# A change to a kernel

A Trainium2 kernel in Tile. Each change is traced through the code before it is run; then its result is given, and at the end why.

## The inputs

From the reference program:

~~~python
D_MODEL = 1024
BATCH = 1
SEQ = 1024
DEPTH = 2
GRID_W = 64
CTX_LEN = 256
EPS = 1e-6
HEAD_DIM = 64
ROPE_BASE = 10000.0
HG_HEADS = 4
HG_DK = 64
HG_DV = 64
HG_QK = HG_HEADS * HG_DK
HG_WIDTH = HG_HEADS * HG_DV
HG_CHUNK = 16
ATT_HEADS = 8
ATT_KV_HEADS = 2
ATT_GROUP = ATT_HEADS // ATT_KV_HEADS
ATT_WIDTH = ATT_HEADS * HEAD_DIM
ATT_KV_WIDTH = ATT_KV_HEADS * HEAD_DIM
WINDOW = 128
ATT_BLOCK = 128
LRU_WIDTH = 256
LRU_BLOCKS = 4
LRU_BLOCK = LRU_WIDTH // LRU_BLOCKS
LRU_C = 8.0
LRU_CONV = 4
LRU_CONV_LEFT = 2
D_FF = 2816
FFN_CONV = 3
MIX_WIDTH = HG_WIDTH + ATT_WIDTH + LRU_WIDTH
IN_SPLITS = (HG_QK, HG_QK, HG_QK, HG_WIDTH, HG_WIDTH, ATT_WIDTH, ATT_KV_WIDTH, ATT_KV_WIDTH, LRU_WIDTH, LRU_WIDTH)
IN_WIDTH = sum(IN_SPLITS)
kernel_name = 'hybrid_hgrn2_swa_rglru_dit_block'
_drawn_inputs = setup_inputs
def setup_inputs(seed: int = 0) -> dict:
    key = jax.random.key(seed)
    ks = jax.random.split(key, 26)
    f32 = jnp.float32
    def nrm(k, shape, scale):
        return jax.random.normal(k, shape, f32) * scale
    d = D_MODEL
    u = jax.random.uniform(ks[18], (DEPTH, 2, LRU_WIDTH), f32, 0.9, 0.999)
    a_base = u ** (1.0 / LRU_C)
    return {
        'x': nrm(ks[0], (BATCH, SEQ, d), 1.0),
        'c': nrm(ks[1], (BATCH, d), 1.0),
        'ctx': nrm(ks[2], (BATCH, CTX_LEN, d), 1.0),
        'c_ctx': nrm(ks[3], (d,), 1.0),
        'ada_w': nrm(ks[4], (DEPTH, d, 6 * d), 0.5 * d ** -0.5),
        'ada_b': nrm(ks[5], (DEPTH, 6 * d), 0.01),
        'norm_mix_g': 1.0 + nrm(ks[6], (DEPTH, d), 0.1),
        'norm_ffn_g': 1.0 + nrm(ks[7], (DEPTH, d), 0.1),
        'w_in': nrm(ks[8], (DEPTH, d, IN_WIDTH), d ** -0.5),
        'hg_lb_raw': 1.0 + nrm(ks[9], (DEPTH, HG_QK), 0.5),
        'hg_norm_g': 1.0 + nrm(ks[10], (DEPTH, HG_WIDTH), 0.1),
        'att_sink': nrm(ks[11], (DEPTH, ATT_HEADS), 0.5),
        'lru_conv_w': nrm(ks[12], (DEPTH, LRU_CONV, LRU_WIDTH), LRU_CONV ** -0.5),
        'lru_conv_b': nrm(ks[13], (DEPTH, LRU_WIDTH), 0.01),
        'lru_w_r': nrm(ks[14], (DEPTH, 2, LRU_BLOCKS, LRU_BLOCK, LRU_BLOCK), LRU_BLOCK ** -0.5),
        'lru_b_r': nrm(ks[15], (DEPTH, 2, LRU_WIDTH), 0.01),
        'lru_w_i': nrm(ks[16], (DEPTH, 2, LRU_BLOCKS, LRU_BLOCK, LRU_BLOCK), LRU_BLOCK ** -0.5),
        'lru_b_i': nrm(ks[17], (DEPTH, 2, LRU_WIDTH), 0.01),
        'lru_lambda': jnp.log(a_base) - jnp.log1p(-a_base),
        'w_out': nrm(ks[19], (DEPTH, MIX_WIDTH, d), MIX_WIDTH ** -0.5),
        'ffn_w_up': nrm(ks[20], (DEPTH, d, 2 * D_FF), d ** -0.5),
        'ffn_conv_w': nrm(ks[21], (DEPTH, FFN_CONV, 2 * D_FF), FFN_CONV ** -0.5),
        'ffn_conv_b': nrm(ks[22], (DEPTH, 2 * D_FF), 0.01),
        'ffn_w_down': nrm(ks[23], (DEPTH, D_FF, d), D_FF ** -0.5),
        'final_norm_g': 1.0 + nrm(ks[24], (d,), 0.1),
    }
def setup_inputs(seed=0):
    import zlib
    import numpy as np
    out = dict(_drawn_inputs(seed))
    spreads = {}
    factors = {'hg_lb_raw': 8.0,
     'hg_norm_g': 4.181,
     'att_sink': 22.424,
     'lru_conv_b': 3.281,
     'lru_b_r': 64.0,
     'lru_b_i': 39.556,
     'ffn_conv_b': 8.0}
    for name, (base, spread) in spreads.items():
        noise = np.random.default_rng([zlib.crc32(name.encode()), seed]).standard_normal(out[name].shape)
        drawn = base * np.exp(spread * noise) if base else spread * noise
        out[name] = jnp.asarray(drawn.astype(out[name].dtype))
    for name, factor in factors.items():
        out[name] = (out[name] * factor).astype(out[name].dtype)
    return out
~~~

## The kernel

This version passes the check below. Parts that the changes do not touch are left out, as marked.

~~~python
from contextlib import ExitStack
import numpy as np
import concourse.bass as bass
import concourse.tile as tile
from concourse import mybir
from concourse._compat import with_exitstack
F32 = mybir.dt.float32
F32R = mybir.dt.float32r
BF16 = mybir.dt.bfloat16
U8 = mybir.dt.uint8
AF = mybir.ActivationFunctionType
ALU = mybir.AluOpType
PSUM = bass.MemoryType.PSUM
DRAM = bass.MemoryType.DRAM
P = 128
D = 1024
KT = 8
T = 1024
C = 256
TT = T + C
DEPTH = 2
EPS = 1e-6
DFF = 2816
NF = DFF // P
INW = 2816
O_Q, O_FF, O_FB, O_I, O_G = 0, 256, 512, 768, 1024
O_AQ, O_AK, O_AV, O_LX, O_LY = 1280, 1792, 1920, 2048, 2304
N4, N2, N1 = 33, 8, 25
def _consts():
    ident = np.eye(P, dtype=np.float32)
    ones = np.full((P, P), 1.0 / D, np.float32)
    blk = np.kron(np.eye(2, dtype=np.float32), np.full((64, 64), 1.0 / 64, np.float32))
# ... lines 33 to 39 left out
    diag = np.tile(s[:, None] == t[None, :], (1, 2)).astype(np.float32)
    i = np.arange(P)
    band = np.stack([np.where(i[None, :] >= i[:, None], 0.0, 1e30),
                     np.where(i[None, :] <= i[:, None], 0.0, 1e30)], 1).astype(np.float32)
    cf = np.concatenate([ident, ones, blk, rot, diag, band.reshape(P, 256)], 1).astype(np.float32)
    lv = np.stack([((s[:, None] // m) ^ 1) == (t[None, :] // m) for m in (1, 2, 4, 8, 16, 32)], 1)
    lv = np.tile(lv, (1, 1, 2)).astype(np.float32)
    inv = (np.float32(10000.0) ** (-np.arange(16, dtype=np.float32) / np.float32(16))).astype(np.float32)
    r = np.repeat(np.arange(T // 64, dtype=np.float32), 64)
    col = np.tile(np.arange(64, dtype=np.float32), T // 64)
    ang = np.concatenate([r[:, None] * inv, col[:, None] * inv], 1).astype(np.float32)
    ang = np.tile(ang, (1, 4)).T.astype(np.float64)
    cs = np.stack([np.cos(ang), np.sin(ang)], 1).astype(np.float32)
    return {"cf": cf, "lv": lv, "cs": np.ascontiguousarray(cs)}
PE_ENGINE = mybir.EngineType.PE
ACT_ENGINE = mybir.EngineType.Activation
POOL_ENGINE = mybir.EngineType.Pool
SP_ENGINE = mybir.EngineType.SP
LN_EXP = "natural_log_exp_and_others"
class InOrder:
    def __init__(self, tc, engine):
        self.tc, self.engine, self.last = tc, engine, None
    def __enter__(self):
        self.n0 = len(self.tc.nc.cur_bb.bb.instructions)
    def __exit__(self, *a):
        dep = mybir.DependencyInfo(mybir.DependencyClass.NoSync, mybir.DependencyReason.DATA)
        for i in self.tc.nc.cur_bb.bb.instructions[self.n0:]:
            if i.engine == self.engine:
                if self.last is not None:
                    self.tc.add_manual_dep(i, self.last, dep, reason="order")
                self.last = i.name
@with_exitstack
def tile_dit(ctx: ExitStack, tc: tile.TileContext, x, c, ctxt, c_ctx, ada_w, ada_b, norm_mix_g, norm_ffn_g,
             w_in, hg_lb_raw, hg_norm_g, att_sink, lru_conv_w, lru_conv_b, lru_w_r, lru_b_r, lru_w_i,
             lru_b_i, lru_lambda, w_out, ffn_w_up, ffn_conv_w, ffn_conv_b, ffn_w_down, final_norm_g,
             cf, lv, cs, out, dbg=None):
    nc = tc.nc
    V, S, G, PE = nc.vector, nc.scalar, nc.gpsimd, nc.tensor
    mult, add, sub = ALU.mult, ALU.add, ALU.subtract
    const = ctx.enter_context(tc.tile_pool(name="const", bufs=1))
    gp = ctx.enter_context(tc.tile_pool(name="gp", bufs=1))
    pp = ctx.enter_context(tc.tile_pool(name="pp", bufs=2, space=PSUM))
    dp = ctx.enter_context(tc.tile_pool(name="dp", bufs=1, space=DRAM))
    def ps(name):
        return pp.tile([P, 1024], F32, tag="a", name=name, bufs=2)
    def pb1(name):
        return pp.tile([P, 512], F32, tag="b", name=name, bufs=4)
    def L(name, dt=F32):
        return gp.tile([P, 1024], dt, tag="h4", name=name, bufs=N4)
    def H2(name, dt=F32):
        return gp.tile([P, 512], dt, tag="h2", name=name, bufs=N2)
    def X(name, dt=F32):
        return gp.tile([P, C], dt, tag="h1", name=name, bufs=N1)
    def wtile(tag, name, dt, bufs=2):
        return gp.tile([P, 1024], dt, tag=tag, name=name, bufs=bufs)
    def tiny(name, shape, bufs):
        return gp.tile(shape, F32, tag=name, name=name, bufs=bufs)
    def tap(name, ap):
        if dbg is not None and name in dbg:
            G.dma_start(out=dbg[name], in_=ap)
    cft = const.tile([P, 896], F32, name="cft")
    nc.sync.dma_start(out=cft, in_=cf)
    ident, ones, blk, rot = (cft[:, i * P:(i + 1) * P] for i in range(4))
    diag = cft[:, 512:640]
    lvt = const.tile([P, 6, P], U8, name="lvt")
    lvf = L("lvf")[:, 0:768].rearrange("p (a b) -> p a b", a=6)
    nc.sync.dma_start(out=lvf, in_=lv)
    V.tensor_copy(out=lvt, in_=lvf)
    bft = const.tile([P, 3, P], BF16, name="bft")
    S.copy(out=bft[:, 0, :], in_=ident)
    S.copy(out=bft[:, 1:3, :], in_=cft[:, 640:896].rearrange("p (a b) -> p a b", a=2))
    identb = bft[:, 0, :]
    sink = const.tile([P, DEPTH, 8], F32, name="sink")
    nc.sync.dma_start(out=sink, in_=att_sink.partition_broadcast(P))
    nsink = const.tile([P, DEPTH, 8], F32, name="nsink")
    S.mul(out=nsink, in_=sink, mul=-1.0)
    rows = {}
    def pack(items):
        n = sum(a.shape[0] for _, a in items)
        rt = H2("rt")[:, 0:P]
        o = 0
        for _, a in items:
            nc.sync.dma_start(out=rt[o:o + a.shape[0], :], in_=a)
            o += a.shape[0]
        p_ = pb1("rps")
        PE.transpose(out=p_[:, 0:n], in_=rt[0:n, :], identity=ident[0:n, 0:n])
        ct = const.tile([P, n], F32, name="col_" + items[0][0])
        V.tensor_copy(out=ct, in_=p_[:, 0:n])
        o = 0
        for nm, a in items:
            rows[nm] = ct[:, o:o + a.shape[0]]
            o += a.shape[0]
    def rv(a, s_):
        return a.rearrange(s_, p=P)
    pack([("c", rv(c, "b (k p) -> (b k) p")), ("cc", rv(c_ctx, "(k p) -> k p")),
          ("ada_b", rv(ada_b, "l (k p) -> (l k) p")), ("nm", rv(norm_mix_g, "l (k p) -> (l k) p"))])
    cl = const.tile([P, KT, 32], F32, name="cl")
    G.memset(cl, 0.0)
    S.activation(out=cl[:, :, 0], in_=rows["c"], func=AF.Silu)
    S.activation(out=cl[:, :, 1], in_=rows["cc"], func=AF.Silu)
    mod = [const.tile([P, 48, 2], F32, name=f"mod{l}") for l in range(DEPTH)]
    def ada_gen(l, t, al, order=None):
        pt = pb1("ada")
        for k in range(KT):
            for hf in range(2):
                wr = al()
                c0 = t * 2048 + hf * 1024
                with order or ExitStack():
                    nc.sync.dma_start(out=wr, in_=ada_w[l, k * P:(k + 1) * P, c0:c0 + 1024])
                for j in range(2):
                    q = 2 * hf + j
                    PE.matmul(out=pt[32 * q:32 * q + 32, 0:512], lhsT=cl[:, k, :], rhs=wr[:, j * 512:(j + 1) * 512],
                              start=(k == 0), stop=(k == KT - 1), tile_position=(0, 32 * q))
                if not (k == KT - 1 and hf == 1):
                    yield
        ev = H2("adaev")
        S.copy(out=ev, in_=pt[:, 0:512])
        pt = pb1("adat")
        for q4 in range(4):
            PE.transpose(out=pt[:, q4 * P:(q4 + 1) * P], in_=ev[:, q4 * P:(q4 + 1) * P], identity=ident)
        src = pt.rearrange("p (q j r) -> p j q r", q=4, j=4)[:, :, :, 0:2]
        b = rows["ada_b"][:, l * 48 + t * 16:l * 48 + t * 16 + 16]
        m_ = mod[l][:, t * 16:(t + 1) * 16, :].rearrange("p (j q) s -> p j q s", j=4)
        V.tensor_tensor(out=m_, in0=src,
                        in1=b.rearrange("p (j q) -> p j q", j=4).unsqueeze(3).to_broadcast([P, 4, 4, 2]), op=add)
        yield
    acol = {}
    def ada_fin(l, which):
        g = rows["nm"] if which == 0 else rows["nf"]
        a = const.tile([P, 2, KT], F32, name=f"acol{l}{which}")
        b0 = 8 + 24 * which
        for s_ in range(2):
            V.scalar_tensor_tensor(out=a[:, s_, :], in0=mod[l][:, b0:b0 + 8, s_], scalar=1.0,
                                   in1=g[:, l * 8:l * 8 + 8], op0=add, op1=mult)
        acol[l, which] = a
    epsc = const.tile([P, 1], F32, name="epsc")
    G.memset(epsc, EPS)
    def rsqrt(o, tmp, v, order):
        with order:
            S.preload_act_table_set(LN_EXP)
            S.activation(out=o, in_=v, func=AF.Ln, bias=epsc)
            S.activation(out=o, in_=o, func=AF.Exp, scale=-0.5)
        S.activation(out=tmp, in_=o, func=AF.Square)
        V.scalar_tensor_tensor(out=tmp, in0=v, scalar=EPS, in1=tmp, op0=add, op1=mult)
        V.tensor_scalar(out=tmp, in0=tmp, scalar1=-0.5, scalar2=1.5, op0=mult, op1=add)
        V.tensor_tensor(out=o, in0=o, in1=tmp, op=mult)
    def rms(ms, n):
        s_, o, t = (ms[:, i, 0:n] for i in range(3))
        with InOrder(tc, ACT_ENGINE):
            S.preload_act_table_set(LN_EXP)
            S.activation(out=o, in_=s_, func=AF.Ln, scale=1.0 / D, bias=epsc)
            S.activation(out=o, in_=o, func=AF.Exp, scale=-0.5)
        V.tensor_scalar(out=s_, in0=s_, scalar1=1.0 / D, scalar2=EPS, op0=mult, op1=add)
        V.tensor_tensor(out=t, in0=o, in1=o, op=mult)
        V.tensor_tensor(out=t, in0=t, in1=s_, op=mult)
        V.tensor_scalar(out=t, in0=t, scalar1=-0.5, scalar2=1.5, op0=mult, op1=add)
        V.tensor_tensor(out=o, in0=o, in1=t, op=mult)
    def rstd_of(xs, n):
        pm = pb1("pm")
        order = InOrder(tc, ACT_ENGINE)
        for k2 in range(4):
            sq = L("sq").rearrange("p (i n) -> p i n", i=2)[:, :, 0:n]
            for i in range(2):
                with order:
                    S.activation(out=sq[:, i, :], in_=xs[2 * k2 + i], func=AF.Square)
            V.tensor_tensor(out=sq[:, 0, :], in0=sq[:, 0, :], in1=sq[:, 1, :], op=add)
            PE.matmul(out=pm[:, 0:n], lhsT=ones, rhs=sq[:, 0, :], start=(k2 == 0), stop=(k2 == 3))
        rs = H2("rs")[:, 0:n]
        r2 = H2("r2")[:, 0:n]
        rsqrt(rs, r2, pm[:, 0:n], order)
        return rs
    def norm_block(xs, hi, lo, sl, l, which, s_):
        w = sl.stop - sl.start
        rs = []
        def step(k):
            A_ = acol[l, which][:, s_, k:k + 1]
            B_ = mod[l][:, 24 * which + k, s_:s_ + 1]
            hm = H2("hm")[:, 0:w]
            V.scalar_tensor_tensor(out=hm, in0=xs[k][:, sl], scalar=A_, in1=rs[0], op0=mult, op1=mult)
            S.activation(out=hi[k][:, sl], in_=hm, func=AF.Identity, bias=B_)
            V.scalar_tensor_tensor(out=lo[k][:, sl], in0=hm, scalar=B_, in1=hi[k][:, sl].bitcast(F32), op0=add, op1=sub)
        return [lambda: rs.append(rstd_of([a[:, sl] for a in xs], w))] + [lambda k=k: step(k) for k in range(KT)]
    def run(steps, n=1000):
        while n > 0 and steps:
            steps.pop(0)()
            n -= 1
    B0, B1, BC = slice(0, 512), slice(512, 1024), slice(0, C)
    def new_h(mk, pre):
        return [mk(f"{pre}h{k}", F32R) for k in range(KT)], [mk(f"{pre}l{k}", F32R) for k in range(KT)]
    def split(hi, lo, raw):
        S.copy(out=hi, in_=raw)
        V.tensor_tensor(out=lo, in0=raw, in1=hi.bitcast(F32), op=sub)
    def k8(t_):
        return t_.rearrange("p (k f) -> p k f", k=KT)
    def load_w(*srcs, ring="wr"):
        raw = wtile(ring, "wr", F32, 1)
        for ks, psl, fs, a in srcs:
            nc.sync.dma_start(out=k8(raw)[psl, ks, fs], in_=a)
        hi = wtile("wh", "wh", F32R)
        lo = wtile("wl", "wl", F32R)
        split(hi, lo, raw)
        return [k8(hi)[:, k, :] for k in range(KT)], [k8(lo)[:, k, :] for k in range(KT)]
    ALL = slice(None)
    def w_cols(w2, c0, n=P):
        return w2[:, c0:c0 + n].rearrange("(k p) f -> p k f", p=P)
    def mm3(o, wh, wl, hh, hl):
        nk = len(wh)
        for k in range(nk):
            for pi in range(3):
                PE.matmul(out=o, lhsT=wl[k] if pi == 2 else wh[k], rhs=hl[k] if pi == 1 else hh[k],
                          start=(k == 0 and pi == 0), stop=(k == nk - 1 and pi == 2))
    def cut(h, sl):
        return [a[:, sl] for a in h[0]], [a[:, sl] for a in h[1]]
    xpark = [dp.tile([P, KT, T], F32, name=f"xpark{i}") for i in range(DEPTH)]
    cpark = dp.tile([P, KT, C], F32, name="cpark")
    adas = []
    def ada_step(n):
        while n > 0 and adas:
            try:
                next(adas[0])
                n -= 1
            except StopIteration:
                adas.pop(0)
    order = InOrder(tc, SP_ENGINE)
    xl = [L(f"x{k}") for k in range(KT)]
    xc = [X(f"xc{k}") for k in range(KT)]
    xn = [L(f"n{k}") for k in range(KT)]
    xnc = [X(f"nc{k}") for k in range(KT)]
    rts = []
    for r in range(TT // P):
        rts.append(L("ld"))
        with order:
            nc.sync.dma_start(out=rts[r], in_=x[0, r * P:(r + 1) * P, :] if r < T // P else ctxt[0, (r - 8) * P:(r - 7) * P, :])
    for r0, n, xs, ns in ((0, 4, xl, xn), (4, 4, xl, xn), (8, 2, xc, xnc)):
        sl = slice(0, 256) if r0 == 8 else slice(r0 * P, (r0 + n) * P)
        ms = tiny("xst", [P, 3, 4], 3)
        def transposed(dst):
            for k in range(KT):
                pt = pb1("xt")
                for r in range(n):
                    PE.transpose(out=pt[:, r * P:(r + 1) * P], in_=rts[r0 + r][:, k * P:(k + 1) * P], identity=ident)
                (S.copy if k % 2 else V.tensor_copy)(out=dst[k][:, sl], in_=pt[:, 0:n * P])
        for r in range(n):
            jk = L("jk")
            S.activation(out=jk, in_=rts[r0 + r], func=AF.Square, accum_out=ms[:, 0, r:r + 1])
        transposed(xs)
        rms(ms, n)
        for r in range(n):
            V.tensor_scalar(out=rts[r0 + r], in0=rts[r0 + r], scalar1=ms[:, 1, r:r + 1], scalar2=None, op0=mult)
        transposed(ns)
    for _ in ada_gen(0, 0, lambda: L("aw"), order):
        pass
    ada_fin(0, 0)
    aring = [["wd"], 0]
    def ada_tile():
        aring[1] += 1
        return wtile(aring[0][aring[1] % len(aring[0])], "aw", F32, 1)
    adas += [ada_gen(l_, t_, ada_tile) for l_, t_ in ((0, 1), (0, 2), (1, 0), (1, 1), (1, 2))]
    hl, hc = new_h(L, "h"), new_h(X, "c")
    for xs, h, sl, s_ in ((xn, hl, B0, 0), (xn, hl, B1, 0), (xnc, hc, BC, 1)):
        for k in range(KT):
            A_, B_, a = acol[0, 0][:, s_, k:k + 1], mod[0][:, k, s_:s_ + 1], xs[k][:, sl]
            S.activation(out=h[0][k][:, sl], in_=a, func=AF.Identity, scale=A_, bias=B_)
            V.tensor_scalar(out=a, in0=a, scalar1=A_, scalar2=B_, op0=mult, op1=add)
            V.tensor_tensor(out=h[1][k][:, sl], in0=a, in1=h[0][k][:, sl].bitcast(F32), op=sub)
    porder = InOrder(tc, POOL_ENGINE)
    with porder:
        G.tensor_copy(out=tiny("pj", [P, 1], 1), in_=acol[0, 0][:, 0, 0:1])
        for k in range(KT):
            G.dma_start(out=xpark[0][:, k, :], in_=xl[k])
            G.dma_start(out=cpark[:, k, :], in_=xc[k])
    late = order
    with late:
        pack([("nf", rv(norm_ffn_g, "l (k p) -> (l k) p")),
              ("lb", rv(hg_lb_raw, "l (k p) -> (l k) p")), ("hn", rv(hg_norm_g, "l (k p) -> (l k) p")),
              ("lcw", rv(lru_conv_w, "l t (k p) -> (l t k) p")), ("lcb", rv(lru_conv_b, "l (k p) -> (l k) p")),
              ("lbr", rv(lru_b_r, "l d (k p) -> (l d k) p")), ("lbi", rv(lru_b_i, "l d (k p) -> (l d k) p")),
              ("lam", rv(lru_lambda, "l d (k p) -> (l d k) p")),
              ("fcb0", rv(ffn_conv_b[0], "(k p) -> k p"))])
        pack([("fcb1", rv(ffn_conv_b[1], "(k p) -> k p")), ("fcw00", rv(ffn_conv_w[0, 0], "(k p) -> k p"))])
        pack([("fcw01", rv(ffn_conv_w[0, 1], "(k p) -> k p")), ("fcw02", rv(ffn_conv_w[0, 2], "(k p) -> k p"))])
        pack([("fcw10", rv(ffn_conv_w[1, 0], "(k p) -> k p")), ("fcw11", rv(ffn_conv_w[1, 1], "(k p) -> k p"))])
        pack([("fcw12", rv(ffn_conv_w[1, 2], "(k p) -> k p"))])
    lbt = const.tile([P, 6, 2], F32, name="lbt")
    r0, r1 = rows["lb"][:, 0:2], rows["lb"][:, 2:4]
    V.tensor_tensor(out=lbt[:, 0, :], in0=r0, in1=r1, op=ALU.max)
    V.tensor_tensor(out=lbt[:, 1, :], in0=r0, in1=lbt[:, 0, :], op=sub)
    V.tensor_tensor(out=lbt[:, 2, :], in0=r1, in1=lbt[:, 0, :], op=sub)
    S.activation(out=lbt[:, 1:3, :], in_=lbt[:, 1:3, :], func=AF.Exp)
    V.tensor_tensor(out=lbt[:, 3, :], in0=lbt[:, 1, :], in1=lbt[:, 2, :], op=add)
    V.reciprocal(out=lbt[:, 3, :], in_=lbt[:, 3, :])
    V.tensor_tensor(out=lbt[:, 4, :], in0=lbt[:, 2, :], in1=lbt[:, 3, :], op=mult)
    V.tensor_scalar(out=lbt[:, 5, :], in0=lbt[:, 4, :], scalar1=-1.0, scalar2=1.0, op0=mult, op1=add)
    lb, oml = lbt[:, 4, :], lbt[:, 5, :]
    lam = const.tile([P, 5, 8], F32, name="lam")
    V.tensor_scalar(out=lam[:, 0, :], in0=rows["lam"], scalar1=-1.0, scalar2=0.0, op0=mult, op1=ALU.max)
    S.activation(out=lam[:, 1, :], in_=rows["lam"], func=AF.Abs)
    S.activation(out=lam[:, 1, :], in_=lam[:, 1, :], func=AF.Exp, scale=-1.0)
    S.activation(out=lam[:, 2, :], in_=lam[:, 1, :], func=AF.Ln, bias=1.0)
    V.tensor_tensor(out=lam[:, 0, :], in0=lam[:, 0, :], in1=lam[:, 2, :], op=add)
    V.tensor_scalar(out=lam[:, 3, :], in0=lam[:, 0, :], scalar1=8.0, scalar2=None, op0=mult)
    V.tensor_scalar(out=lam[:, 4, :], in0=lam[:, 0, :], scalar1=-8.0, scalar2=None, op0=mult)
    UN = ((0, C), (C, 512), (C + 512, 512))
    KVN = ({c_: c_ + 1 for c_ in range(9)}, {1: 0, 0: 9, **{c_: c_ - 1 for c_ in range(3, 10)}})
    def hsl(hd):
        return slice(64 * hd, 64 * hd + 64)
    def vw(t_, off, dims):
        return bass.AP(t_.tensor, t_.offset + off, [list(t_.ap[0])] + [list(d) for d in dims])
    def sel(t_, m, w, q0, n):
        return vw(t_, q0, [(2 * m, n // (2 * m)), (w + m, 2), (1, m)])
    def mixers(l, hl, hc):
        want = l < DEPTH - 1
        W = w_in[l]
        def proj(srcs, lat=True, cx=True):
            wh, wl = load_w(*srcs)
            pl = pc = None
            if lat:
                pl = ps("pl")
                for b in (B0, B1):
                    mm3(pl[:, b], wh, wl, *cut(hl, b))
            if cx:
                pc = pb1("pc")[:, 0:C]
                mm3(pc, wh, wl, *cut(hc, BC))
            ada_step(2)
            return pl, pc
        def pr(c0, **kw):
            return proj([(ALL, ALL, ALL, w_cols(W, c0))], **kw)
        wiv = []
        for k0 in range(0, KT, 2):
            raw, hi, lo = (f_[:, 0:768].rearrange("p (k f) -> p k f", k=2) for f_ in (L("ivr"), L("ivh", F32R), L("ivl", F32R)))
            rows_ = W[k0 * P:(k0 + 2) * P]
            with late if l == 0 else ExitStack():
                nc.sync.dma_start(out=raw[:, :, 0:256], in_=rows_[:, O_I:O_I + 256].rearrange("(k p) f -> p k f", p=P))
                nc.sync.dma_start(out=raw[:, :, 256:384], in_=rows_[:, O_AV:O_AV + P].rearrange("(k p) f -> p k f", p=P))
            split(hi, lo, raw)
            wiv += [(hi[:, i, :], lo[:, i, :]) for i in range(2)]
        it = [H2("itc"), L("it1"), L("it2")]
        it = [a.rearrange("p (c f) -> p c f", f=256) for a in it]
        vtl, vtc = L("vt").rearrange("p (c f) -> p c f", f=P), X("vtc").rearrange("p (c f) -> p c f", f=P)
        def vt(ch):
            return vtc[:, ch, :] if ch < 2 else vtl[:, ch - 2, :]
        for ch in list(range(2, 10)) + [0, 1]:
            hh, t0 = (hc, ch * P) if ch < 2 else (hl, (ch - 2) * P)
            po = pb1("iv")
            for k in range(KT):
                for pi in range(3):
                    PE.matmul(out=po[:, 0:384], lhsT=hh[1 if pi == 1 else 0][k][:, t0:t0 + P],
                              rhs=wiv[k][1 if pi == 2 else 0], start=(k == 0 and pi == 0), stop=(k == 7 and pi == 2))
            S.copy(out=it[(ch + 2) // 4][:, ch if ch < 2 else (ch - 2) % 4, :], in_=po[:, 0:256])
            V.tensor_copy(out=vt(ch), in_=po[:, 256:384])
        def hg_in(p):
            fk = L("FKc").rearrange("p (a t) -> p a t", a=4)
            F2 = [fk[:, 0:2, :]] + [L("F2").rearrange("p (d t) -> p d t", d=2) for _ in range(2)]
            K2 = [fk[:, 2:4, :]] + [L("K2").rearrange("p (d t) -> p d t", d=2) for _ in range(2)]
            def srcs_of(pl, pc):
                return [pc, pl[:, B0], pl[:, B1]]
            for d, o_ in ((0, O_FF), (1, O_FB)):
                pl, pc = pr(o_ + p * P)
                for g, a in enumerate(srcs_of(pl, pc)):
                    S.activation(out=F2[g][:, d, :], in_=a, func=AF.Sigmoid)
                    S.activation(out=K2[g][:, d, :], in_=a, func=AF.Sigmoid, scale=-1.0)
                    if l > 0:
                        V.tensor_scalar(out=F2[g][:, d, :], in0=F2[g][:, d, :], scalar1=oml[:, p:p + 1],
                                        scalar2=lb[:, p:p + 1], op0=mult, op1=add)
            pl, pc = pr(O_Q + p * P, cx=want)
            qpl = L("qp")
            qp = [X("qpc") if want else None, qpl[:, B0], qpl[:, B1]]
            for g, a in enumerate(srcs_of(pl, pc)):
                if a is None:
                    continue
                sg = H2("sg")[:, 0:UN[g][1]]
                S.activation(out=sg, in_=a, func=AF.Sigmoid)
                if l > 0:
# ... lines 413 to 419 left out
        def hg_scan(p, F2, K2, qp):
            oSl, oSc = L("oS"), (X("oSc") if want else None)
            oS = [oSc, oSl[:, B0], oSl[:, B1]]
            STl = L("ST").rearrange("p (d c e) -> p d c e", d=2, e=64)
            STc = X("STc").rearrange("p (d c e) -> p d c e", d=2, e=64)
            def ST(d, ch):
                return STc[:, d, ch, :] if ch < 2 else STl[:, d, ch - 2, :]
            Tc, Q2 = {}, [None] * 3
            for g in (1, 2, 0):
# ... lines 429 to 431 left out
                f2, k2, q_ = F2[g], K2[g], qp[g]
                hasq = q_ is not None
                def scores(kw, view, across=0):
                    z = qz[zi[0] % 2]
                    zi[0] += 1
                    for hd in range(2):
                        o_ = z[hsl(hd), hd, 0:w]
                        if len(view.shape) == 4:
                            o_ = o_.rearrange("p (b h i) -> p b h i", h=2, i=view.shape[3])
                        S.copy(out=o_, in_=view[hsl(hd)])
                    pv = pb1("hd").rearrange("p (c f) -> p c f", f=P)[:, 0:nch]
                    for ci in range(nch):
                        for hf in range(2):
                            b = ci * P + (hf ^ across) * 64
                            PE.matmul(out=pv[64 * hf:64 * hf + 64, ci, :].rearrange("p (h t) -> p h t", h=2), lhsT=kw(ci, hf),
                                      rhs=z[:, :, b:b + 64], start=True, stop=True)
                    return pv
                if hasq:
                    q2 = (L("Q2") if g else H2("Q2"))[:, 0:2 * w].rearrange("p (d t) -> p d t", d=2)
                    Q2[g] = q2
                    V.tensor_tensor(out=q2[:, 1, :], in0=q_, in1=f2[:, 0, :], op=mult)
                    V.tensor_tensor(out=q2[:, 0, :], in0=q_, in1=f2[:, 1, :], op=mult)
                    kd = H2("kd")[:, 0:w]
                    V.tensor_tensor(out=kd, in0=k2[:, 0, :], in1=k2[:, 1, :], op=add)
                    Sx = (L("Sx") if g else H2("Sx"))[:, 0:2 * w].rearrange("p (c o f) -> p c o f", o=2, f=P)
                    pv = scores(lambda ci, hf: kd[:, ci * P + hf * 64:ci * P + hf * 64 + 64], q_)
                    V.tensor_tensor(out=Sx[:, :, 0, :], in0=pv, in1=diag.unsqueeze(1).to_broadcast([P, nch, P]), op=mult)
                Tm = f2
                m = 1
                for li in range(7):
                    nm_ = w // m
                    nb = nm_ // 2
                    if hasq and m < 64:
                        ks = H2("ks")[:, 0:w]
                        S.copy(out=ks.rearrange("p (b h i) -> p b h i", h=2, i=m), in_=sel(k2, m, w, 0, w))
                        pv = scores(lambda ci, hf: ks[:, ci * P + hf * 64:ci * P + hf * 64 + 64], sel(q2, m, w, 0, w))
                        V.copy_predicated(out=Sx[:, :, 0, :], mask=lvt[:, li, :].unsqueeze(1).to_broadcast([P, nch, P]), data=pv)
                    elif hasq:
                        pv = scores(lambda ci, hf: k2[:, hf, ci * P + hf * 64:ci * P + hf * 64 + 64],
                                    sel(q2, m, w, 0, w), 1)
                        S.copy(out=Sx[:, :, 1, :], in_=pv)
                    if hasq:
                        tq = vw(Tm, nm_ + 1, [(2, nb), (-(nm_ + 1), 2), (0, m)])
# ... lines 475 to 477 left out
                    if m < 64:
                        Tn = (H2 if nm_ > C else X)("Tn")[:, 0:nm_].rearrange("p (d t) -> p d t", d=2)
                    else:
                        Tn = tiny("tc", [P, 2, 4], 6)[:, :, 0:nch]
                    V.tensor_tensor(out=Tn, in0=Tm[:, :, 0::2], in1=Tm[:, :, 1::2], op=mult)
                    Tm = Tn
                    m *= 2
                Tc[g] = Tm
                if hasq:
                    po = [pb1("ho") for _ in range(2)]
                    for ci in range(nch):
                        for hd in range(2):
                            for hf in range(2):
                                v_ = it[g][hsl(hf), ci, (2 * p + hd) * 64:(2 * p + hd) * 64 + 64]
                                s_ = Sx[hsl(hf), ci, :, hd * 64:hd * 64 + 64]
                                o_ = po[hf][hsl(hd), ci * P:(ci + 1) * P]
                                PE.matmul(out=o_.rearrange("p (o t) -> p o t", o=2), lhsT=v_,
                                          rhs=s_ if hf == 0 else s_[:, ::-1, :], start=True, stop=True)
                    S.copy(out=oS[g], in_=po[0][:, 0:w])
                    V.tensor_tensor(out=oS[g], in0=oS[g], in1=po[1][:, 0:w], op=add)
                kt = (L if g else H2)("kt")[:, 0:2 * w].rearrange("p (d f) -> p d f", d=2)
                for d in range(2):
                    po = pb1("kt")
                    for ci in range(nch):
                        PE.transpose(out=po[:, ci * P:(ci + 1) * P], in_=k2[:, d, ci * P:(ci + 1) * P], identity=ident)
                    S.copy(out=kt[:, d, :], in_=po[:, 0:w])
                po = pb1("kv")
                pv = po[:, 0:2 * nch * 64].rearrange("p (d c e) -> p d c e", d=2, e=64)
                for d in range(2):
                    cis = [ci for ci in range(nch) if ch0 + ci in KVN[d]]
                    for ci in cis:
                        for hd in range(2):
                            PE.matmul(out=pv[hsl(hd), d, ci, :], lhsT=kt[:, d, ci * P + 64 * hd:ci * P + 64 * hd + 64],
                                      rhs=it[g][:, ci, (2 * p + hd) * 64:(2 * p + hd) * 64 + 64], start=True, stop=True)
                    if g == 0:
                        for ci in cis:
                            S.copy(out=ST(d, KVN[d][ci]), in_=pv[:, d, ci, :])
                    else:
                        a, n = cis[0], len(cis)
                        b = KVN[d][ch0 + a] - 2
                        S.copy(out=STl[:, d, b:b + n, :], in_=pv[:, d, a:a + n, :])
            def dec(d, ch):
                g = 0 if ch < 2 else 1 + (ch - 2) // 4
                ci = ch - UN[g][0] // P
                return Tc[g][:, d, ci:ci + 1]
            for d, order in ((0, list(range(10))), (1, [1, 0] + list(range(9, 1, -1)))):
                for a, b in zip(order[1:], order[2:]):
                    V.scalar_tensor_tensor(out=ST(d, b), in0=ST(d, a), scalar=dec(d, a), in1=ST(d, b), op0=mult, op1=add)
            for g, (t0, w) in enumerate(UN):
                if Q2[g] is None:
                    continue
                po = pb1("hi")
                for ci in range(w // P):
                    ch = t0 // P + ci
                    ds = [d for d in range(2) if ch != (0, 1)[d]]
                    for d in ds:
                        for hd in range(2):
                            PE.matmul(out=po[hsl(hd), ci * P:(ci + 1) * P], lhsT=ST(d, ch)[hsl(hd)],
                                      rhs=Q2[g][hsl(hd), 1 - d, ci * P:(ci + 1) * P], start=(d == ds[0]), stop=(d == ds[-1]))
                V.tensor_tensor(out=oS[g], in0=oS[g], in1=po[:, 0:w], op=add)
            return oS
        ypl = dp.tile([P, 4, T], F32, name=f"ypl{l}")
        ypc = dp.tile([P, 4, C], F32, name=f"ypc{l}")
        def hg_out(p):
            pl, pc = pr(O_G + p * P, cx=want)
            for g, a in enumerate((pc, pl[:, B0], pl[:, B1])):
                if a is None:
                    continue
                w = UN[g][1]
                gs, o2, rr = H2("gs")[:, 0:w], H2("o2")[:, 0:w], H2("rr")[:, 0:w]
                o_ = oSs[p][g]
                S.activation(out=gs, in_=a, func=AF.Sigmoid)
                V.scalar_tensor_tensor(out=gs, in0=a, scalar=rows["hn"][:, 2 * l + p:2 * l + p + 1], in1=gs, op0=mult, op1=mult)
                order = InOrder(tc, ACT_ENGINE)
                with order:
                    S.activation(out=o2, in_=o_, func=AF.Square)
                pm = pb1("pm2")
                PE.matmul(out=pm[:, 0:w], lhsT=blk, rhs=o2, start=True, stop=True)
# ... lines 556 to 571 left out
        order = InOrder(tc, ACT_ENGINE)
        def act(**kw):
            with order:
                S.activation(**kw)
        for p in range(2):
            pl, pc = pr(O_LX + p * P)
            def cw(j):
                i = (l * 4 + j) * 2 + p
                return rows["lcw"][:, i:i + 1]
# ... lines 581 to 590 left out
            R_, I_, H_, A_ = {}, {}, {}, {}
# ... lines 592 to 633 left out
        qsp = dp.tile([P, 10, 8, P], F32, name=f"qsp{l}")
# ... lines 635 to 637 left out
        def roped(pl, b):
            a = H2("ra")
            S.copy(out=a, in_=pl[:, b])
            pr_ = pb1("rot")
            PE.matmul(out=pr_, lhsT=rot, rhs=a, start=True, stop=True)
            t2, r = H2("rb"), H2("rc")
            V.tensor_tensor(out=t2, in0=pr_, in1=snt[:, b], op=mult)
            G.tensor_tensor(out=r, in0=a, in1=cst[:, b], op=mult)
            V.tensor_tensor(out=r, in0=r, in1=t2, op=add)
            return r
        KH, KL = [[None] * 2 for _ in range(2)], [[None] * 2 for _ in range(2)]
# ... lines 649 to 676 left out
        def att_keys(qb):
            return [] if qb < 2 else list(range(max(2, qb - 1), min(10, qb + 2)))
        order, porder = InOrder(tc, PE_ENGINE), InOrder(tc, POOL_ENGINE)
# ... lines 680 to 755 left out
        LT, LP = 6, 11
        pvs, done = [], set()
        def att_load(g_):
            if g_ < len(grp):
                qb, kv = grp[g_]
                qt = H2("qt", F32R).rearrange("p (h t) -> p h t", t=P)
                with porder:
                    G.dma_start(out=qt, in_=qsp[:, qb, 4 * kv:4 * kv + 4])
                qts[qb, kv] = qt
# ... lines 765 to 787 left out
        for s_ in range(4):
# ... lines 789 to 791 left out
        s_ = 4
# ... lines 793 to 810 left out
    def project_out(l, y, xl, xc):
        yl, yc, ya = y
        W = w_out[l]
        def one(m, wh, wl, o, t0, w):
            for ci, c0 in enumerate(range(0, w, 256)):
                for ki, k in enumerate((2, 3, 4, 5)):
# ... lines 817 to 844 left out
    def ffn(l, h, xs, hc_, xc, last=False):
        WU, WD = ffn_w_up[l], ffn_w_down[l]
        u_, acts, wd = {}, {}, {}
        jobs = [(0, h, T)] + ([(1, hc_, C)] if hc_ is not None else [])
        def up_w(f, val):
            return load_w((ALL, ALL, ALL, w_cols(WU, (f + NF * val) * P)))
# ... lines 851 to 855 left out
            def cw(j):
                return rows[f"fcw{l}{j}"][:, col:col + 1]
# ... lines 858 to 887 left out
        def load_down(f):
            raw = wtile("wd", "dr", F32, 1)
            nc.sync.dma_start(out=raw, in_=WD[f * P:(f + 1) * P, :])
            dh, dl = L("dh", F32R), L("dl", F32R)
            split(dh, dl, raw)
            wd[f] = (dh, dl)
        def down(fs, s_, b):
            w = b.stop - b.start
            x_ = xc if s_ else xs
            for m in range(KT):
                c_ = slice(m * P, (m + 1) * P)
                po = pb1("pd")[:, 0:w]
                mm3(po, [wd[f][0][:, c_] for f in fs], [wd[f][1][:, c_] for f in fs],
                    [acts[s_, f][0][:, b] for f in fs], [acts[s_, f][1][:, b] for f in fs])
                V.scalar_tensor_tensor(out=x_[m][:, b], in0=po, scalar=mod[l][:, 40 + m, s_:s_ + 1], in1=x_[m][:, b],
                                       op0=mult, op1=add)
                yield m
# ... lines 905 to 923 left out
    def norm_final(r):
        pt = ps("fo")
        for k in range(KT):
            PE.transpose(out=pt[:, k * P:(k + 1) * P], in_=xl[k][:, r * P:(r + 1) * P], identity=ident)
        ot = L("ot")
        ms = tiny("xst", [P, 3, 4], 3)
        S.activation(out=ot, in_=pt, func=AF.Square, accum_out=ms[:, 0, 0:1])
        rms(ms, 1)
        V.scalar_tensor_tensor(out=ot, in0=pt, scalar=ms[:, 1, 0:1], in1=fing, op0=mult, op1=mult)
        nc.sync.dma_start(out=out[0, r * P:(r + 1) * P, :], in_=ot)
# ... lines 934 to 936 left out
        xl = [L(f"x{k}") for k in range(KT)]
        xc = [X(f"xc{k}") for k in range(KT)] if want else None
# ... lines 939 to 949 left out
        f_ = ffn(l, h2, xl, h2c, xc, not want)
# ... lines 951 to 982 left out
_INS = ['x', 'c', 'ctx', 'c_ctx', 'ada_w', 'ada_b', 'norm_mix_g', 'norm_ffn_g', 'w_in', 'hg_lb_raw', 'hg_norm_g',
        'att_sink', 'lru_conv_w', 'lru_conv_b', 'lru_w_r', 'lru_b_r', 'lru_w_i', 'lru_b_i', 'lru_lambda', 'w_out',
        'ffn_w_up', 'ffn_conv_w', 'ffn_conv_b', 'ffn_w_down', 'final_norm_g']
_OUTS = [((1, 1024, 1024), 'float32')]
def kernel(**inputs):
# ... lines 988 to 994 left out
    for name in _INS:
        a = _np.ascontiguousarray(inputs[name])
        arrays[f"in_{name}_dram"] = a
        args.append(nc.dram_tensor(f"in_{name}_dram", a.shape, _mybir.dt.from_np(a.dtype), kind="ExternalInput").ap())
    for name, a in _consts().items():
        arrays[f"const_{name}_dram"] = a
        args.append(nc.dram_tensor(f"const_{name}_dram", a.shape, _mybir.dt.from_np(a.dtype), kind="ExternalInput").ap())
    for i, (shape, dtype) in enumerate(_OUTS):
        dt = _mybir.dt.from_np(_np.dtype(dtype))
        args.append(nc.dram_tensor(f"out_{i}_dram", shape, dt, kind="ExternalOutput").ap())
# ... lines 1005 to 1010 left out
~~~

## The check

Each version is built for the chip and then run in the instruction-level simulator with its race detector on. The run must end, and the outputs must be finite and agree with the reference within bounds. A version can fail by a data race, a semaphore race, a deadlock, NaN or inf, wrong values, a read of memory that it has not written, or a refusal by the build. The simulator fills memory that was never written with NaN and refuses most reads of bytes that still belong to an earlier tile. Tile gives a tile its slot at its first write; tiles of one tag take their slots in the order in which the code first writes them, while other ready work may be reordered; a deadlock over slots is found when the kernel is built.

## Change 1, to the kernel above

~~~diff
--- before.py
+++ after.py
@@ -98,21 +98,9 @@
         if dbg is not None and name in dbg:
             G.dma_start(out=dbg[name], in_=ap)
     cft = const.tile([P, 896], F32, name="cft")
-    nc.sync.dma_start(out=cft, in_=cf)
+    nc.sync.dma_start(out=cft[:, 0:P], in_=cf[:, 0:P])
     ident, ones, blk, rot = (cft[:, i * P:(i + 1) * P] for i in range(4))
     diag = cft[:, 512:640]
-    lvt = const.tile([P, 6, P], U8, name="lvt")
-    lvf = L("lvf")[:, 0:768].rearrange("p (a b) -> p a b", a=6)
-    nc.sync.dma_start(out=lvf, in_=lv)
-    V.tensor_copy(out=lvt, in_=lvf)
-    bft = const.tile([P, 3, P], BF16, name="bft")
-    S.copy(out=bft[:, 0, :], in_=ident)
-    S.copy(out=bft[:, 1:3, :], in_=cft[:, 640:896].rearrange("p (a b) -> p a b", a=2))
-    identb = bft[:, 0, :]
-    sink = const.tile([P, DEPTH, 8], F32, name="sink")
-    nc.sync.dma_start(out=sink, in_=att_sink.partition_broadcast(P))
-    nsink = const.tile([P, DEPTH, 8], F32, name="nsink")
-    S.mul(out=nsink, in_=sink, mul=-1.0)
     rows = {}
     def pack(items):
         n = sum(a.shape[0] for _, a in items)
@@ -183,10 +171,11 @@
         V.scalar_tensor_tensor(out=tmp, in0=v, scalar=EPS, in1=tmp, op0=add, op1=mult)
         V.tensor_scalar(out=tmp, in0=tmp, scalar1=-0.5, scalar2=1.5, op0=mult, op1=add)
         V.tensor_tensor(out=o, in0=o, in1=tmp, op=mult)
-    def rms(ms, n):
+    def rms(ms, n, order=None):
         s_, o, t = (ms[:, i, 0:n] for i in range(3))
-        with InOrder(tc, ACT_ENGINE):
-            S.preload_act_table_set(LN_EXP)
+        with order or InOrder(tc, ACT_ENGINE):
+            if order is None:
+                S.preload_act_table_set(LN_EXP)
             S.activation(out=o, in_=s_, func=AF.Ln, scale=1.0 / D, bias=epsc)
             S.activation(out=o, in_=o, func=AF.Exp, scale=-0.5)
         V.tensor_scalar(out=s_, in0=s_, scalar1=1.0 / D, scalar2=EPS, op0=mult, op1=add)
@@ -260,55 +249,103 @@
                 n -= 1
             except StopIteration:
                 adas.pop(0)
-    order = InOrder(tc, SP_ENGINE)
+    late, sact = InOrder(tc, SP_ENGINE), InOrder(tc, ACT_ENGINE)
+    onec = const.tile([P, P], F32, name="onec")
+    G.memset(onec, 1.0)
+    with sact:
+        S.preload_act_table_set(LN_EXP)
     xl = [L(f"x{k}") for k in range(KT)]
     xc = [X(f"xc{k}") for k in range(KT)]
-    xn = [L(f"n{k}") for k in range(KT)]
-    xnc = [X(f"nc{k}") for k in range(KT)]
-    rts = []
-    for r in range(TT // P):
+    jk = L("jk")
+    rts, rss = [], []
+    def load_x():
+        r = len(rts)
         rts.append(L("ld"))
-        with order:
-            nc.sync.dma_start(out=rts[r], in_=x[0, r * P:(r + 1) * P, :] if r < T // P else ctxt[0, (r - 8) * P:(r - 7) * P, :])
-    for r0, n, xs, ns in ((0, 4, xl, xn), (4, 4, xl, xn), (8, 2, xc, xnc)):
-        sl = slice(0, 256) if r0 == 8 else slice(r0 * P, (r0 + n) * P)
+        with late:
+            nc.sync.dma_start(out=rts[r], in_=x[0, r * P:(r + 1) * P, :] if r < 8 else ctxt[0, (r - 8) * P:(r - 7) * P, :])
+    def take_x(r0, n, dst, sl):
         ms = tiny("xst", [P, 3, 4], 3)
-        def transposed(dst):
-            for k in range(KT):
-                pt = pb1("xt")
-                for r in range(n):
-                    PE.transpose(out=pt[:, r * P:(r + 1) * P], in_=rts[r0 + r][:, k * P:(k + 1) * P], identity=ident)
-                (S.copy if k % 2 else V.tensor_copy)(out=dst[k][:, sl], in_=pt[:, 0:n * P])
         for r in range(n):
-            jk = L("jk")
-            S.activation(out=jk, in_=rts[r0 + r], func=AF.Square, accum_out=ms[:, 0, r:r + 1])
-        transposed(xs)
-        rms(ms, n)
+            with sact:
+                S.activation(out=jk, in_=rts[r0 + r], func=AF.Square, accum_out=ms[:, 0, r:r + 1])
+        rms(ms, n, sact)
+        dg = H2("dg")[:, 0:n * P]
         for r in range(n):
-            V.tensor_scalar(out=rts[r0 + r], in0=rts[r0 + r], scalar1=ms[:, 1, r:r + 1], scalar2=None, op0=mult)
-        transposed(ns)
-    for _ in ada_gen(0, 0, lambda: L("aw"), order):
+            V.tensor_scalar(out=dg[:, r * P:(r + 1) * P], in0=ident, scalar1=ms[:, 1, r:r + 1], scalar2=None, op0=mult)
+        for k in range(KT):
+            pt = pb1("xt")
+            for r in range(n):
+                PE.transpose(out=pt[:, r * P:(r + 1) * P], in_=rts[r0 + r][:, k * P:(k + 1) * P], identity=ident)
+            (S.copy if k % 2 else V.tensor_copy)(out=dst[k][:, sl], in_=pt[:, 0:n * P])
+        pr_ = pb1("rsb")[:, 0:n * P]
+        PE.matmul(out=pr_, lhsT=onec, rhs=dg, start=True, stop=True)
+        rs = H2("rsb")[:, 0:n * P]
+        S.copy(out=rs, in_=pr_)
+        rss.append(rs)
+    def first_h(h, xs, sl, off, rs, s_):
+        for k in range(KT):
+            A_, B_ = acol[0, 0][:, s_, k:k + 1], mod[0][:, k, s_:s_ + 1]
+            hm = H2("hm")[:, 0:sl.stop - sl.start]
+            V.scalar_tensor_tensor(out=hm, in0=xs[k][:, sl], scalar=A_, in1=rs[:, sl.start - off:sl.stop - off], op0=mult, op1=mult)
+            S.activation(out=h[0][k][:, sl], in_=hm, func=AF.Identity, bias=B_)
+            V.scalar_tensor_tensor(out=h[1][k][:, sl], in0=hm, scalar=B_, in1=h[0][k][:, sl].bitcast(F32), op0=add, op1=sub)
+    for _ in range(8):
+        load_x()
+    first = ada_gen(0, 0, lambda: L("aw"), late)
+    take_x(0, 4, xl, B0)
+    take_x(4, 4, xl, B1)
+    for _ in first:
         pass
     ada_fin(0, 0)
+    def load_iv(W, order):
+        o_ = []
+        for k0 in range(0, KT, 2):
+            r_ = wtile(("wr", "wd")[k0 // 2 % 2], "ivr", F32, 1)
+            hl_ = (L("ivh", F32R), L("ivl", F32R)) if k0 else (wtile("wh", "ivh", F32R), wtile("wl", "ivl", F32R))
+            raw, hi, lo = (f_[:, 0:768].rearrange("p (k f) -> p k f", k=2) for f_ in (r_, *hl_))
+            rows_ = W[k0 * P:(k0 + 2) * P]
+            with order:
+                nc.sync.dma_start(out=raw[:, :, 0:256], in_=rows_[:, O_I:O_I + 256].rearrange("(k p) f -> p k f", p=P))
+                nc.sync.dma_start(out=raw[:, :, 256:384], in_=rows_[:, O_AV:O_AV + P].rearrange("(k p) f -> p k f", p=P))
+            split(hi, lo, raw)
+            o_ += [(hi[:, i, :], lo[:, i, :]) for i in range(2)]
+        return o_, raw
+    hl = new_h(L, "h")
+    first_h(hl, xl, slice(0, 256), 0, rss[0], 0)
+    wiv0, last_raw = load_iv(w_in[0], late)
+    load_x()
+    load_x()
+    first_h(hl, xl, slice(256, 512), 0, rss[0], 0)
+    first_h(hl, xl, B1, 512, rss[1], 0)
+    take_x(8, 2, xc, BC)
+    hc = new_h(X, "c")
+    first_h(hc, xc, BC, 0, rss[2], 1)
     aring = [["wd"], 0]
     def ada_tile():
         aring[1] += 1
         return wtile(aring[0][aring[1] % len(aring[0])], "aw", F32, 1)
     adas += [ada_gen(l_, t_, ada_tile) for l_, t_ in ((0, 1), (0, 2), (1, 0), (1, 1), (1, 2))]
-    hl, hc = new_h(L, "h"), new_h(X, "c")
-    for xs, h, sl, s_ in ((xn, hl, B0, 0), (xn, hl, B1, 0), (xnc, hc, BC, 1)):
-        for k in range(KT):
-            A_, B_, a = acol[0, 0][:, s_, k:k + 1], mod[0][:, k, s_:s_ + 1], xs[k][:, sl]
-            S.activation(out=h[0][k][:, sl], in_=a, func=AF.Identity, scale=A_, bias=B_)
-            V.tensor_scalar(out=a, in0=a, scalar1=A_, scalar2=B_, op0=mult, op1=add)
-            V.tensor_tensor(out=h[1][k][:, sl], in0=a, in1=h[0][k][:, sl].bitcast(F32), op=sub)
     porder = InOrder(tc, POOL_ENGINE)
     with porder:
-        G.tensor_copy(out=tiny("pj", [P, 1], 1), in_=acol[0, 0][:, 0, 0:1])
+        G.tensor_copy(out=tiny("pj", [P, 1], 1), in_=last_raw[:, 0, 0:1])
         for k in range(KT):
             G.dma_start(out=xpark[0][:, k, :], in_=xl[k])
             G.dma_start(out=cpark[:, k, :], in_=xc[k])
-    late = order
+    with late:
+        nc.sync.dma_start(out=cft[:, P:896], in_=cf[:, P:896])
+    lvt = const.tile([P, 6, P], U8, name="lvt")
+    lvf = L("lvf")[:, 0:768].rearrange("p (a b) -> p a b", a=6)
+    sink = const.tile([P, DEPTH, 8], F32, name="sink")
+    with late:
+        nc.sync.dma_start(out=lvf, in_=lv)
+        nc.sync.dma_start(out=sink, in_=att_sink.partition_broadcast(P))
+    V.tensor_copy(out=lvt, in_=lvf)
+    bft = const.tile([P, 3, P], BF16, name="bft")
+    S.copy(out=bft[:, 0, :], in_=ident)
+    S.copy(out=bft[:, 1:3, :], in_=cft[:, 640:896].rearrange("p (a b) -> p a b", a=2))
+    identb = bft[:, 0, :]
+    nsink = const.tile([P, DEPTH, 8], F32, name="nsink")
+    S.mul(out=nsink, in_=sink, mul=-1.0)
     with late:
         pack([("nf", rv(norm_ffn_g, "l (k p) -> (l k) p")),
               ("lb", rv(hg_lb_raw, "l (k p) -> (l k) p")), ("hn", rv(hg_norm_g, "l (k p) -> (l k) p")),
@@ -364,15 +401,7 @@
             return pl, pc
         def pr(c0, **kw):
             return proj([(ALL, ALL, ALL, w_cols(W, c0))], **kw)
-        wiv = []
-        for k0 in range(0, KT, 2):
-            raw, hi, lo = (f_[:, 0:768].rearrange("p (k f) -> p k f", k=2) for f_ in (L("ivr"), L("ivh", F32R), L("ivl", F32R)))
-            rows_ = W[k0 * P:(k0 + 2) * P]
-            with late if l == 0 else ExitStack():
-                nc.sync.dma_start(out=raw[:, :, 0:256], in_=rows_[:, O_I:O_I + 256].rearrange("(k p) f -> p k f", p=P))
-                nc.sync.dma_start(out=raw[:, :, 256:384], in_=rows_[:, O_AV:O_AV + P].rearrange("(k p) f -> p k f", p=P))
-            split(hi, lo, raw)
-            wiv += [(hi[:, i, :], lo[:, i, :]) for i in range(2)]
+        wiv = wiv0 if l == 0 else load_iv(W, ExitStack())[0]
         it = [H2("itc"), L("it1"), L("it2")]
         it = [a.rearrange("p (c f) -> p c f", f=256) for a in it]
         vtl, vtc = L("vt").rearrange("p (c f) -> p c f", f=P), X("vtc").rearrange("p (c f) -> p c f", f=P)
~~~

### Trace

1. The hunks in order.
- Constants: the `cft` load shrinks to columns 0:128. `lvt`, `lvf`, `bft`, `identb`, `sink` and `nsink` move down.
- `rms`: gains `order`, which skips the preload.
- Prologue: new `onec` (const), chains `late` (SP) and `sact` (ACT), one `jk`, and the functions `load_x`, `take_x` and `first_h`. `xn` and `xnc` go. New tiles are `dg`, `rsb` and `hm` (tag h2) and `rsb` (PSUM tag b).
- `load_iv`: tags wr, wd, wh, wl and h4. It is called early for layer 0.
- Parking: `pj` now reads `last_raw`. The rest of `cft`, then `lvf` and `sink`, are loaded on `late`.
- `mixers`: `wiv` comes from `wiv0` or `load_iv`.

2. Could a read reach `cft` columns 128:896 before they are written? Prologue readers of `cft` are `pack` (`ident[0:n, 0:n]`), `ada_gen` (`identity=ident`), and `take_x` (`ident`, as transpose identity and as `in0`). All lie in columns 0:128. `ones` is read only in `rstd_of`, which printed prologue lines never call. `diag`, `blk` and `rot` are read inside `mixers`. The `bft` copies come after `nc.sync.dma_start(out=cft[:, P:896], in_=cf[:, P:896])` in the code, so Tile records a read-after-write there. The two loads touch disjoint bytes.

3. Late names: `identb`, `lvt`, `sink` and `nsink` are now bound after the prologue functions, but none of those functions reads them. `order` at outer scope disappears. `mixers` binds its own `order`, and its one printed use of `late` is deleted. Lines 934 to 982 are partly left out, so a use of the old name there cannot be checked.

4. Is the arithmetic the same? `dg[p, r*128+j] = ident[p,j] * ms[p,1,r]`, a diagonal block per row tile. `PE.matmul(out=pr_, lhsT=onec, rhs=dg)` computes `onec.T @ dg`, so every partition m gets the rstd of token r*128+j in column r*128+j. For n=4 that is 512 columns, one bank; for n=2, 256. The transposes place token r*128+j in the same column of `dst[k]`. So `hm = x * A * rs`, `hi` rounds `hm + B`, and `lo = (hm + B) - hi`, which is the form `norm_block` uses.

Indices: the call with `slice(256, 512), 0` reads `rs[:, 256:512]`; `B1, 512` reads `rs[:, 0:512]`; `BC, 0` reads `rs[:, 0:256]`. All are written.

5. Operands. `tensor_scalar` on VectorE takes SBUF `ident` and a `[P,1]` scalar. The matmul output is in PSUM, and ScalarE copies it out. `first_h` has no PSUM operand. GpSimd reads only SBUF: `onec`, `last_raw[:, 0, 0:1]` and `pj`. The view of `last_raw` is `[P,2,384]`, so that slice is `[P,1]`, matching `pj`.

6. Does dropping the preload inside `rms` leave Ln with the wrong table? `sact` preloads LN_EXP once, but the two Silu activations for `cl` are outside `sact` and may run afterwards. The Trainium skill's ScalarE page says a compiler pass puts a load before each activation that needs one. The kernel itself runs `lam`'s Exp and Ln with no preload, so preload is a placement hint rather than the only loader. A stray Silu costs time.

7. `jk` is one tile written ten times by ScalarE and never read. The writes are chained in `sact` and Tile orders write-after-write. `ms[:,0]` is read by Ln before VectorE overwrites it in `rms`; that is a tracked WAR.

8. h4 slots (33), in first-write order: `ld0..7` (8), `jk` (1), `x0..7` (8) make 17, then 16 `aw` tiles make 33. `aw` is requested 8 k times 2 halves = 16. Next come 16 `h`/`l` tiles, which need freed slots. `ld0..7` free after `take_x`'s transposes, and `aw` frees after its matmuls. Neither wait depends on a later SP DMA. Live then: x 8, jk 1, h/l 16 = 25. `ivh`/`ivl` for k0 = 2, 4, 6 add 6, making 31. `ld8` and `ld9` make 33. Exactly full: is there a cycle? The next h4 tile is `lvf`, the 34th. It waits for `ld8`, `ld9` or `jk`, all finished by `take_x(8, 2, xc, BC)`, which precedes it and needs only tags h2, h1, b and xst. The x tiles free after parking.

9. The SP chain `late`: ld0..7, aw 0..15, eight iv DMAs, ld8, ld9, cft rest, lvf, sink, packs. Raw iv tiles alternate wr, wd, wr, wd with one slot each. k0=4 on wr waits for the k0=0 split, which writes free wh/wl slots. k0=6 on wd waits for the k0=2 split, which needs an h4 slot after h/l, hence `first_h(0:256)`. That needs `acol` (aw, earlier in the chain) and `rss[0]` (ld, earlier). No later DMA is needed, so the chain runs forward.

10. h2 slots (8): rt, dg, rsb0, dg, rsb1, adaev, then hm repeatedly. rsb0 lives to the second `first_h` call and rsb1 to the third. At worst the live set is two rsb plus a few short-lived tiles. When dg2 and rsb2 come, rsb0 and rsb1 have their last readers earlier in the code. h1: xc 8 plus c 16 = 24, and vtc makes 25, within N1 with `xnc` gone. PSUM tag b: each `xt` and `rsb` is emptied before the later ones need its slot, and `first` runs its body only after both `take_x` calls, so `ada` holds no bank during them.

11. wh/wl hold k0=0 weights until the iv matmuls. The next printed `load_w` is in `proj`, called after that loop, and a second slot exists anyway. wd: `last_raw` is read by Pool's `pj` copy before the next wd tile, which is an `aw` tile in `ada_step`; Tile's release includes that read. For layer 1 the `ExitStack()` is entered four times in turn, which is harmless after each exit. Its wr/wd tiles follow consumers that the printed lines empty at once (`split` after `dr`, matmuls after `aw`). Prefetches in `ffn` or the layer loop are left out.

12. Space, bytes per partition. h4 33*4096 = 135168; h2 16384; h1 25600; wr and wd 8192; wh and wl 16384: 201728. Const: cft 3584, lvt 768, bft 768, sinks 128, columns 512+448+352*3+176 = 2192, cl 1024, mod 768, acol 256, lbt, lam and epsc 212, giving 9700. `onec` adds 512. Printed tiny tiles: xst 144, tc 192, pj 4, giving 340. Sum 212280 of about 212992 (208 KiB usable), before small padding. That leaves roughly 0.6 KiB. Tiles in the left-out lines cannot be added, so this is tight but shows no overflow.

13. Pool order: `pj` now waits for the iv load into columns 0:256 of `last_raw`, then the sixteen parking DMAs follow. These read `xl` and `xc` after the `take_x` writes, as tracked dependencies. `first_h` does not modify x, so parked values are raw x, as before.

14. Weighing: the riskiest new access is `ld8`/`ld9` at h4 occupancy 33 of 33 on the shared SP chain. It closes because `take_x(8, 2, xc, BC)` precedes `lvf` and needs nothing later on SP. The residual risk is the 512 bytes of `onec` against unseen tiles. A pass is forecast.

Verdict before the run: it passes the check (chance of passing: 77 in 100).

### Result

The version passed the check.

## Why change 1 passed

A near version deadlocked:

~~~text
DeadlockException: Deadlock detected!
Tile aw_1038 (needed by I-1039, InstDMACopy from kernel.py::136) is waiting for a slot of tag 'wd' of pool 'gp' (bufs=1); all of that tag's slots are held by aw_1034.
Tile ld_416 (needed by I-417, InstDMACopy from kernel.py::265) is waiting for a slot of tag 'h4' of pool 'gp' (bufs=33); all of that tag's slots are held by hh0_338, hh1_339, hh2_340, hh3_341, hh4_342, hh5_343, hh6_344, hh7_345, hl0_346, hl1_347, hl2_348, hl3_349, hl4_350, hl5_351, hl6_352, hl7_353, ivh_387, ivh_394, ivh_401, ivh_408, ivl_388, ivl_395, ivl_402, ivl_409, jk_107, ld_414, x1_92, x2_93, x3_94, x4_95, x5_96, x6_97, x7_98.
[cut]
~~~

From that version to this one:

~~~diff
--- before.py
+++ after.py
@@ -301,5 +301,7 @@
         o_ = []
         for k0 in range(0, KT, 2):
-            raw, hi, lo = (f_[:, 0:768].rearrange("p (k f) -> p k f", k=2) for f_ in (L("ivr"), L("ivh", F32R), L("ivl", F32R)))
+            r_ = wtile(("wr", "wd")[k0 // 2 % 2], "ivr", F32, 1)
+            hl_ = (L("ivh", F32R), L("ivl", F32R)) if k0 else (wtile("wh", "ivh", F32R), wtile("wl", "ivl", F32R))
+            raw, hi, lo = (f_[:, 0:768].rearrange("p (k f) -> p k f", k=2) for f_ in (r_, *hl_))
             rows_ = W[k0 * P:(k0 + 2) * P]
             with order:
~~~

The easiest break was the h4 pool during the layer 0 prologue. The rule is in the code: `N4` is 33 slots, and a tile holds its slot until its last access.

When `ld8` and `ld9` load, the held set is 16 h/l, eight x, `jk`, and the iv hi/lo tiles. The `wr`/`wd` raw tiles and `wtile("wh", "ivh", F32R)` with its `wl` twin move the k0 = 0 pair and every raw tile out of h4. Six iv tiles remain: 16 + 8 + 1 + 6 = 31, and the two loads fill 33.

The near version keeps eight there. Its message lists 16 h/l, eight ivh/ivl, `jk_107`, `ld_414` and `x1_92` to `x7_98`, which is 33, with `ld_416` refused. None can free: the next park after x0's is `cpark[:, k, :]` from `xc0`, which needs the refused tile through `take_x(8, 2, xc, BC)`. The iv tiles wait for the context chunks, which need `hc`, and `jk` for that same take. x0 alone is gone, likely parked, and made room for one load. The `aw_1038` wait is likely a consequence.

On a chip. No chip run of this version is shown, and a pass in the simulator leaves that open.

The trace in hindsight. Step 8 decided it: its count of 31, then 33, is right: the near run's list with the departed x0 and the refused `ld_416` added is 35, two iv tiles more. It did not note that x1 to x7 cannot free, because parks alternate with `cpark`; the full count still fits.
Step 5, "GpSimd reads only SBUF: `onec`": GpSimd writes `onec` and `pj`; it reads `last_raw`, and the DMAs on its queue read `xl` and `xc`.
Step 12, "roughly 0.6 KiB": about 212,800 − 212280 is about 500 bytes, about 0.5 KiB before the padding that the step leaves out of its sum.
The result settles the space doubt of step 12, which rested on left-out tiles, the outer `order` name in step 3, and the left-out prefetches in step 11.

To carry over. When loads or weight tiles are moved ahead of a prologue step in a shared-tag pool, count every tile held at the last load before the consumer that frees them, including tiles whose release is chained behind that load.
